# A change to a kernel

A Trainium2 kernel in Tile. Each change is traced through the code before it is run; then its result is given, and at the end why.

## The inputs

From the reference program:

~~~python
D_MODEL = 1024
BATCH = 1
SEQ = 2048
DEPTH = 1
GRID_W = 64
CTX_LEN = 256
N_FOURIER_GROUPS = 4
FOURIER_GROUP_DIM = 128
FOURIER_WIDTH = N_FOURIER_GROUPS * FOURIER_GROUP_DIM
NA_HEADS = 8
HEAD_DIM = 64
NA_WIDTH = NA_HEADS * HEAD_DIM
IN_WIDTH = FOURIER_WIDTH + 3 * NA_WIDTH
WIN_ROWS = 8
WIN_COLS = 16
N_BRANCHES = 2
D_FF = 4 * D_MODEL
ROPE_THETA = 10000.0
NORM_EPS = 1e-6
N_MOD = 6
kernel_name = "hybrid_fourier_natten_dit_block"
_drawn_inputs = setup_inputs
def setup_inputs(seed: int = 0) -> dict:
    key = jax.random.key(seed)
    ks = jax.random.split(key, 20)
    nrm = lambda k, shape, s: jax.random.normal(k, shape, jnp.float32) * s
    return {
        "x": nrm(ks[0], (BATCH, SEQ, D_MODEL), 1.0),
        "c": nrm(ks[1], (BATCH, D_MODEL), 1.0),
        "ctx": nrm(ks[2], (BATCH, CTX_LEN, D_MODEL), 1.0),
        "c_ctx": nrm(ks[3], (D_MODEL,), 1.0),
        "w_ada": nrm(ks[4], (DEPTH, D_MODEL, N_MOD * D_MODEL), D_MODEL ** -0.5),
        "b_ada": nrm(ks[5], (DEPTH, N_MOD * D_MODEL), 0.02),
        "norm1_g": 1.0 + nrm(ks[6], (DEPTH, D_MODEL), 0.02),
        "norm2_g": 1.0 + nrm(ks[7], (DEPTH, D_MODEL), 0.02),
        "w_in": nrm(ks[8], (DEPTH, D_MODEL, IN_WIDTH), D_MODEL ** -0.5),
        "q_norm_g": 1.0 + nrm(ks[9], (DEPTH, HEAD_DIM), 0.02),
        "k_norm_g": 1.0 + nrm(ks[10], (DEPTH, HEAD_DIM), 0.02),
        "rpb": nrm(ks[11], (DEPTH, NA_HEADS, 2 * WIN_ROWS - 1, 2 * WIN_COLS - 1), 0.1),
        "w_branch_gate": nrm(ks[12], (DEPTH, D_MODEL, N_BRANCHES * D_MODEL), D_MODEL ** -0.5),
        "w_fourier_out": nrm(ks[13], (DEPTH, FOURIER_WIDTH, D_MODEL), FOURIER_WIDTH ** -0.5),
        "w_attn_out": nrm(ks[14], (DEPTH, NA_WIDTH, D_MODEL), NA_WIDTH ** -0.5),
        "w_out": nrm(ks[15], (DEPTH, D_MODEL, D_MODEL), D_MODEL ** -0.5),
        "w_mlp1": nrm(ks[16], (DEPTH, D_MODEL, D_FF), D_MODEL ** -0.5),
        "w_mlp2": nrm(ks[17], (DEPTH, D_FF, D_MODEL), D_FF ** -0.5),
    }
def setup_inputs(seed=0):
    import zlib
    import numpy as np
    out = dict(_drawn_inputs(seed))
    spreads = {}
    factors = {'norm1_g': 8.0, 'norm2_g': 3.38, 'q_norm_g': 8.0, 'k_norm_g': 8.0, 'rpb': 8.0}
    for name, (base, spread) in spreads.items():
        noise = np.random.default_rng([zlib.crc32(name.encode()), seed]).standard_normal(out[name].shape)
        drawn = base * np.exp(spread * noise) if base else spread * noise
        out[name] = __import__('jax').numpy.asarray(drawn.astype(out[name].dtype))
    for name, factor in factors.items():
        out[name] = (out[name] * factor).astype(out[name].dtype)
    return out
~~~

## The kernel

This version passes the check below. Parts that the changes do not touch are left out, as marked.

~~~python
from contextlib import ExitStack, nullcontext
import concourse.bass as bass
import concourse.tile as tile
from concourse import mybir
from concourse.masks import make_identity
from concourse._compat import with_exitstack
# ... lines 7 to 12 stand in the diff
AX = mybir.AxisListType
PSUM = bass.MemoryType.PSUM
DRAM = bass.MemoryType.DRAM
D = 1024
S = 2048
C = 256
KT = D // 128
# ... lines 20 to 36 left out
def view(t, off, dims):
    return bass.AP(tensor=t.tensor, offset=t.offset + off, ap=[list(t.ap[0])] + [list(d) for d in dims])
# ... lines 39 to 41 left out
def dit_block(ctx: ExitStack, tc: tile.TileContext, a, out, taps=None, upto=9):
    nc = tc.nc
    act, dve, pool, pe, sp = nc.scalar, nc.vector, nc.gpsimd, nc.tensor, nc.sync
    def sbuf(name, side="left"):
        return tc.alloc_tile_pool(name=name, bufs=1, side=side, reuse_waits="tile")
    def psum(name, bufs, side="left"):
        return tc.alloc_tile_pool(name=name, bufs=bufs, side=side, space=PSUM, reuse_waits="tile")
    last_mm = [None]
    def mm3(ps, ops, start=True, stop=True):
        n = 3 * len(ops)
        i = 0
        for lh, ll, rh, rl in ops:
            for l, r in ((lh, rh), (lh, rl), (ll, rh)):
                last_mm[0] = pe.matmul(ps, l, r, start=(start and i == 0), stop=(stop and i == n - 1))
                i += 1
    def split_on(eng_lo, hi, lo, src, eng_hi=None):
        if eng_hi is None:
            act.activation(hi, src, AF.Copy)
# ... lines 60 to 63 left out
    def scratch(name, shape, dt=F32):
        return dp.tile(shape, dt, tag=name, name=name)
    fT = scratch("fT", [4, 128, S])
    gT = scratch("gT", [16, 128, S])
    qH = scratch("qH", [4, 128, S], F16)
    qL = scratch("qL", [4, 128, S], F16)
    kHL = scratch("kHL", [4, 2, 2, 64, S + C], F16)
    vF = scratch("vF", [18, 128, 512])
    v2 = scratch("v2", [4, 4, 64, 8, 256], F16)
    v2c = scratch("v2c", [2, 128, H * 128], F16)
    tT = [scratch(f"tT{c}", [16, 120, TCOL[c]]) for c in range(3)]
    yF = scratch("yF", [2, 2, 128, 1024])
    y64 = scratch("y64", [4, 1024])
    wfr = scratch("wfr", [4, 63, D])
# ... lines 78 to 84 stand in the diff
    make_identity(nc, ident)
    ones = cp.tile([128, 128], F32, tag="ones", name="ones")
# ... lines 87 to 92 stand in the diff
    ABc = cp.tile([128, 16], F32, tag="ABc", name="ABc")
    AB2 = cp.tile([128, 16], F32, tag="AB2", name="AB2")
    sil = cp.tile([128, 16], F32, tag="sil", name="sil")
    vecT = cp.tile([128, 80], F32, tag="vecT", name="vecT")
    g1r = cp.tile([128, D], F32, tag="g1r", name="g1r")
    g2r = cp.tile([128, D], F32, tag="g2r", name="g2r")
    vmax = cp.tile([128, 40], F32, tag="vmax", name="vmax")
    vsc = cp.tile([128, 4], F32, tag="vsc", name="vsc")
    qsc = cp.tile([128, 6], F32, tag="qsc", name="qsc")
    w1m = cp.tile([128, 16], F32, tag="w1m", name="w1m")
    w2m = cp.tile([128, 16], F32, tag="w2m", name="w2m")
    msc = cp.tile([128, 6], F32, tag="msc", name="msc")
    hsc = cp.tile([128, 4], F32, tag="hsc", name="hsc")
    col = cp.tile([128, 6], F32, tag="col", name="col")
# ... lines 107 to 109 left out
    def rstd_from(pool_, ss, n, inv, name, eps=EPS):
# ... lines 111 to 113 left out
        pool.tensor_tensor(rs, ms, mhalf[:, :n], op=ALU.pow)
        return rs
    pa = sbuf("p1a", "right")
    pb = sbuf("p1b")
    mmp = psum("p1mm", 4, "right")
    tpp = psum("p1tp", 2)
    adp = psum("p1ad", 1)
    xhs = []
    last_load, ordered = [None], [True]
    def load(dst, src):
        with tc.issue_after(last_load[0].ins) if ordered[0] and last_load[0] else nullcontext():
            last_load[0] = sp.dma_start(dst, src)
    def load_x(src, r0, name, xh=None, sq_on_dve=False, scale_on_dve=False):
        if xh is None:
            xh = pb.tile([128, D], F32, tag="xh", name=f"xh_{name}", bufs=5)
        load(xh, src[r0:r0 + 128, :])
        sq = pb.tile([128, D], F32, tag="xsq", name=f"xsq_{name}")
        ss = pb.tile([128, 1], F32, tag="ss", name=f"ss_{name}", bufs=4)
        if sq_on_dve:
            dve.tensor_tensor_reduce(out=sq, in0=xh, in1=xh, op0=ALU.mult, op1=ALU.add, scale=1.0, scalar=0.0, accum_out=ss)
        else:
            act.activation(sq, xh, AF.Square, accum_out=ss)
        rs = rstd_from(pb, ss, 1, 1.0 / D, name)
        if scale_on_dve:
            dve.tensor_scalar(out=xh, in0=xh, scalar1=rs, scalar2=None, op0=ALU.mult)
        else:
            act.activation(xh, xh, AF.Copy, scale=rs)
        return xh
    def hx_k(xhs, k, hx, ab, name, t_on_act=False):
        hH, hL = hx
        w = hH.shape[2]
        tp = tpp.tile([128, 512], F32, tag="tp", name=f"tp_{name}_{k}")[:, :w]
        for i, xh in enumerate(xhs):
            pe.transpose(tp[:, i * 128:(i + 1) * 128], xh[:, k * 128:(k + 1) * 128], ident)
        sc, bi = ab[:, 8 + k:9 + k], ab[:, k:k + 1]
        t = pb.tile([128, 512], F32, tag="ht", name=f"ht_{name}_{k}", bufs=2)[:, :w]
        act.activation(hH[:, k, :], tp, AF.Identity, bias=bi, scale=sc)
        if t_on_act:
            act.activation(t, tp, AF.Identity, bias=bi, scale=sc)
        else:
            dve.tensor_scalar(out=t, in0=tp, scalar1=sc, scalar2=bi, op0=ALU.mult, op1=ALU.add)
        dve.tensor_tensor(out=hL[:, k, :], in0=t, in1=hH[:, k, :].bitcast(F32), op=ALU.subtract)
    def build(hx, xhs, ab, name):
        w = hx.shape[3]
        for k in range(KT):
            tp = tpp.tile([128, 512], F32, tag="tp", name=f"tp_{name}_{k}")[:, :w]
            for i, xh in enumerate(xhs):
                pe.transpose(tp[:, i * 128:(i + 1) * 128], xh[:, k * 128:(k + 1) * 128], ident)
            sc, bi = ab[:, 8 + k:9 + k], ab[:, k:k + 1]
            t = pb.tile([128, 512], F32, tag="ht", name=f"ht_{name}_{k}", bufs=2)[:, :w]
            if k % 2:
                dve.tensor_scalar(out=t, in0=tp, scalar1=sc, scalar2=bi, op0=ALU.mult, op1=ALU.add)
            else:
                act.activation(t, tp, AF.Identity, bias=bi, scale=sc)
            act.activation(hx[:, 0, k], t, AF.Copy)
            dve.tensor_tensor(out=hx[:, 1, k], in0=t, in1=hx[:, 0, k], op=ALU.subtract)
        return hx
# ... lines 171 to 173 left out
    def norm_scale(ab, i, name):
        m = pb.tile([128, 6], F32, tag="hsm", name=f"hsm{name}")
        for o in range(2):
            dve.tensor_reduce(out=m[:, o:o + 1], in_=ab[:, 8 * o:8 * o + 8], axis=AX.X, op=ALU.max, apply_absolute_value=True)
        ps = adp.tile([128, 512], F32, tag="ad", name=f"phs{name}")
        pe.transpose(ps[0:2, :128], m[:, 0:2], ident)
        dve.tensor_reduce(out=m[0:2, 2:3], in_=ps[0:2, :128], axis=AX.X, op=ALU.max)
        dve.tensor_scalar(out=m[0:2, 3:5], in0=ident[0:2, 0:2], scalar1=m[0:2, 2:3], scalar2=None, op0=ALU.mult)
        ps = adp.tile([128, 512], F32, tag="ad", name=f"phb{name}")
        pe.matmul(ps[:, 0:2], ones[0:2, :], m[0:2, 3:5], start=True, stop=True)
        dve.tensor_copy(m[:, 0:2], ps[:, 0:2])
        p2 = hsc[:, 2 * i + 1:2 * i + 2]
        dve.scalar_tensor_tensor(out=p2, in0=m[:, 1:2], scalar=32.0, in1=m[:, 0:1], op0=ALU.mult, op1=ALU.add)
        power_of_two(p2, HTOP, 1.0e-6)
        dve.reciprocal(hsc[:, 2 * i:2 * i + 1], p2)
        dve.tensor_scalar(out=ab, in0=ab, scalar1=hsc[:, 2 * i:2 * i + 1], scalar2=None, op0=ALU.mult)
    def ada_load(c0, c1, name, wt=None):
        if wt is None:
            wt = pb.tile([128, KT, 256], F32, tag="awt", name=f"awt{name}", bufs=2)
        for i, c in enumerate((c0, c1)):
            load(wt[:, :, i * 128:(i + 1) * 128], w_ada[:, c:c + 128].rearrange("(k p) n -> p k n", p=128))
        return wt
    def ada_sum(wt, s0, name):
        acc = pb.tile([128, 2, 256], F32, tag="aacc", name=f"aacc{name}", bufs=2)
        for k in range(KT):
            o, sc = acc[:, k % 2, :], sil[:, s0 + k:s0 + k + 1]
            if k < 2:
                dve.tensor_scalar(out=o, in0=wt[:, k, :], scalar1=sc, scalar2=None, op0=ALU.mult)
            else:
                dve.scalar_tensor_tensor(out=o, in0=wt[:, k, :], scalar=sc, in1=o, op0=ALU.mult, op1=ALU.add)
        dve.tensor_tensor(out=acc[:, 0, :], in0=acc[:, 0, :], in1=acc[:, 1, :], op=ALU.add)
        return acc[:, 0, :]
    def ada_cols(dst, j, c0, gain, name, acc):
        ps = adp.tile([128, 512], F32, tag="ad", name=f"ad{name}")
        for i in range(2):
            pe.matmul(ps[:, i:i + 1], acc[:, i * 128:(i + 1) * 128], ones[:, 0:1], start=True, stop=True)
        b = 32 + c0 // 128
        dve.tensor_tensor(out=view(dst, j, [[8, 2]]), in0=ps[:, 0:2], in1=view(vecT, b, [[8, 2]]), op=ALU.add)
        dve.scalar_tensor_tensor(out=dst[:, 8 + j:9 + j], in0=dst[:, 8 + j:9 + j], scalar=1.0, in1=gain,
                                 op0=ALU.add, op1=ALU.mult)
    def side_work():
        for dst, d0, s0, g0, o in ((ABc, 0, 8, 16, "c"), (AB2, 3 * D, 0, 24, "m")):
            for k in range(KT):
                c0 = d0 + k * 128
                acc = ada_sum(ada_load(c0, c0 + D, f"{o}{k}"), s0, f"{o}{k}")
                yield
                ada_cols(dst, k, c0, vecT[:, g0 + k:g0 + k + 1], f"{o}{k}", acc)
                yield
            if o == "c":
                norm_scale(ABc, 1, "c")
                yield
        for g, c0 in ((g1r, 2 * D), (g2r, 5 * D)):
            for c in range(0, D, 256):
                acc = ada_sum(ada_load(c0 + c, c0 + c + 128, f"g{c0 + c}"), 0, f"g{c0 + c}")
                yield
                br = pb.tile([120, 16, 32], F32, tag="wm", name=f"br{c0 + c}")[0:1, 0:8, :].rearrange("p a b -> p (a b)")
                sp.dma_start(br, b_ada[:, c0 + c:c0 + c + 256])
                dve.tensor_tensor(out=acc[0:1, :], in0=acc[0:1, :], in1=br, op=ALU.add)
                ps = adp.tile([128, 512], F32, tag="ad", name=f"adg{c0 + c}")
                pe.matmul(ps[:, :256], ones, acc, start=True, stop=True)
                act.activation(g[:, c:c + 256], ps[:, :256], AF.Copy)
                yield
        sp.dma_start(wfr, raw(a["w_fourier_out"][0], 127 * D, [[128 * D, 4], [-D, 63], [1, D]]))
        r = pb.tile([120, 128], F32, tag="rp", name="rp")
# ... lines 238 to 240 left out
        for ct in range(3):
            w, off = TCOL[ct], 16 * TOFF[ct]
            t = pb.tile([120, 16, 32], F32, tag="wm", name=f"wm{ct}")[:, :, :w]
            sp.dma_start(t, a["wmask"][:, off:off + 16 * w].rearrange("o (c k) -> o c k", c=16).broadcast_to([120, 16, w]))
            pool.tensor_tensor(t, t, view(r, 63 + (0, -8, -8)[ct], [[-1, 16], [1, w]]), op=ALU.subtract)
            sp.dma_start(tT[ct].rearrange("c d k -> d c k"), t)
            yield
        for i in range(32):
            wt = pb.tile([128, KT, 256], F32, tag="awt", name=f"w12m{i}", bufs=2).rearrange("p k n -> p (k n)")
            j = i % 16
            if i < 16:
                sp.dma_start(wt, a["w_mlp1"][0, j // 2 * 128:(j // 2 + 1) * 128, j % 2 * 2048:(j % 2 + 1) * 2048])
# ... lines 253 to 259 stand in the diff
            dve.tensor_reduce(out=m[:, i:i + 1], in_=src, axis=AX.X, op=ALU.max, apply_absolute_value=True)
        ps = adp.tile([128, 512], F32, tag="ad", name="pms")
        pe.transpose(ps[0:4, :128], m[:, 0:4], ident)
        dve.tensor_reduce(out=m[0:4, 4:5], in_=ps[0:4, :128], axis=AX.X, op=ALU.max)
        dve.tensor_scalar(out=m[0:4, 5:9], in0=ident[0:4, 0:4], scalar1=m[0:4, 4:5], scalar2=None, op0=ALU.mult)
# ... lines 265 to 270 stand in the diff
        for i, top in enumerate((BTOP, BTOP, WTOP, ATOP)):
            dve.tensor_scalar(out=m[:, i:i + 1], in0=m[:, i:i + 1], scalar1=1.0e-12, scalar2=2.0 / top, op0=ALU.max, op1=ALU.mult)
        dve.tensor_scalar(out=m[:, 0:4].bitcast(I32), in0=m[:, 0:4].bitcast(I32), scalar1=0x7F800000, scalar2=None, op0=ALU.bitwise_and)
        dve.reciprocal(msc[:, 0:4], m[:, 0:4])
        dve.tensor_tensor(out=m[:, 4:5], in0=m[:, 0:1], in1=m[:, 1:2], op=ALU.mult)
        dve.tensor_tensor(out=msc[:, 3:4], in0=msc[:, 3:4], in1=m[:, 4:5], op=ALU.mult)
        dve.tensor_tensor(out=msc[:, 4:5], in0=m[:, 3:4], in1=m[:, 3:4], op=ALU.mult)
# ... lines 278 to 282 left out
    def tick():
        with tc.issue_after(last_load[0].ins):
            for o in beside:
                next(o, None)
    def load_raw(w, c0, name):
        wt = pa.tile([128, KT, 256], F32, tag="wst", name=f"ws_{name}", bufs=2)
        for g in range(2):
# ... lines 290 to 306 stand in the diff
            dve.tensor_tensor(out=u[:, 1 + i:2 + i], in0=p2, in1=hsc[:, 2 * i + 1:2 * i + 2], op=ALU.mult)
            if name[0] in "qk":
# ... lines 309 to 315 stand in the diff
            act.activation(r[:, 0, ks], wt[:, ks], AF.Copy, scale=u[:, 0:1])
# ... lines 317 to 325 stand in the diff
        w, u = wu
        for m in range(2):
            ps = mmp.tile([128, 512], F32, tag="mm", name=f"ps_{name}_{m}")
            ms = slice(m * 128, (m + 1) * 128)
# ... lines 330 to 335 stand in the diff
            g = pb.tile([128, 64], F32, tag=f"gain{qk}", name=f"gain{qk}")
            sp.dma_start(g, a[f"{qk}_norm_g"].broadcast_to([128, 64]))
            gain[qk] = g
        dve.tensor_scalar(out=gain["q"], in0=gain["q"], scalar1=-0.125, scalar2=None, op0=ALU.mult)
        for i, qk in enumerate("qk"):
            p2 = qsc[:, i:i + 1]
            dve.tensor_reduce(out=p2, in_=gain[qk], axis=AX.X, op=ALU.max, apply_absolute_value=True)
            dve.tensor_scalar(out=p2, in0=p2, scalar1=1.0e-6, scalar2=1.0 / QTOP, op0=ALU.max, op1=ALU.mult)
            dve.tensor_scalar(out=p2.bitcast(I32), in0=p2.bitcast(I32), scalar1=0x7F800000, scalar2=None, op0=ALU.bitwise_and)
            dve.reciprocal(qsc[:, 2 + i:3 + i], p2)
            dve.tensor_scalar(out=gain[qk], in0=gain[qk], scalar1=qsc[:, 2 + i:3 + i], scalar2=None, op0=ALU.mult)
        for i in range(2):
            dve.tensor_tensor(out=qsc[:, 4 + i:5 + i], in0=qsc[:, 2 * i:2 * i + 1], in1=qsc[:, 2 * i + 1:2 * i + 2], op=ALU.mult)
    def load_rope():
        for nm in ("cos", "sin"):
            both = pb.tile([128, 2, 16, 64], F32, tag="r" + nm, name=f"r{nm}")
            for i, qk in enumerate("qk"):
                r = both[:, i]
# ... lines 354 to 365 stand in the diff
            mm3(ps, [(h[:, 0, k, cs], h[:, 1, k, cs], w[:, 0, k], w[:, 1, k]) for k in range(KT)])
            sq = pb.tile([128, 256], F32, tag="sq", name=f"sq_{nm}", bufs=2)
            act.activation(sq, ps, AF.Square)
            ss = pb.tile([128, 4], F32, tag="ss4", name=f"ss_{nm}", bufs=2)
            dve.tensor_reduce(out=ss, in_=sq.rearrange("p (h d) -> p h d", d=64), axis=AX.X, op=ALU.add)
            rs = rstd_from(pb, ss, 4, 1.0 / 64, nm, eps)
# ... lines 372 to 382 stand in the diff
                for o in (0, 16):
                    dve.tensor_tensor(out=view(qr, o, [[32, 8], [1, 16]]), in0=view(t1, o, [[32, 8], [1, 16]]),
# ... lines 385 to 393 stand in the diff
                    dst = [view(t_, p * 512 + 2 * i * 16, [[16, 2], [128, 4], [1, 16]]) for t_ in (sH, sL)]
                    act.activation(dst[0], src, AF.Copy)
                    dve.tensor_tensor(out=dst[1], in0=src, in1=dst[0], op=ALU.subtract)
            else:
# ... lines 398 to 412 stand in the diff
        for i in range(h.shape[3] // 128):
            nm = f"{name}_{i}"
# ... lines 415 to 426 stand in the diff
    sp.dma_start(vec[16:24, :], a["norm1_g"].rearrange("o (k p) -> (o k) p", p=128))
    sp.dma_start(vec[24:32, :], a["norm2_g"].rearrange("o (k p) -> (o k) p", p=128))
    sp.dma_start(vec[32:80, :], b_ada.rearrange("o (k p) -> (o k) p", p=128))
    def hx_room(name):
        return pa.tile([128, 2, KT, 512], F16, tag="hx", name=name, bufs=4)
    spare = [hx_room(f"spare{i}").bitcast(F32).rearrange("p o k t -> p (o k t)") for i in range(2)]
    spare = [t[:, o:o + 2048] for t in spare for o in (0, 2048)]
    spare.append(pb.tile([128, 2, KT, C], F16, tag="hc", name="sparec").bitcast(F32).rearrange("p o k t -> p (o k t)"))
    spare.append(pb.tile([128, 2, 16, 64], F32, tag="rcos", name="sparer").rearrange("p o t d -> p (o t d)"))
    def first_load(k):
        room = spare[k].rearrange("p (k n) -> p k n", n=256) if k < 6 else None
        return ada_load(k * 128, D + k * 128, f"s{k}", room)
    first_ada = {0: first_load(0)}
    xhs = [load_x(x2, i * 128, f"00{i}", sq_on_dve=i == 3) for i in range(4)]
    ps = adp.tile([128, 512], F32, tag="ad", name="pvec")
    pe.transpose(ps[:, :80], vec, ident[:80, :80])
    dve.tensor_copy(vecT, ps[:, :80])
    e = pb.tile([128, 16], F32, tag="e", name="e")
# ... lines 445 to 450 left out
    f_, q_, k_, v_ = [[(p, w_in, i * 512 + u * 256, u) for u in range(2)] for i, p in enumerate("fqkv")]
    g_ = [("g", w_g, u * 256, u) for u in range(8)]
    seq = [f_, g_[4:6], (q_[0], g_[0]), (q_[1], g_[1]), v_, (k_[0], g_[2]), (k_[1], g_[3]), g_[6:8]]
    def load_pair_unit(n, u):
        kind, w, c0, i = seq[n][u]
        return load_unit(w, c0, f"{kind}{i}")
    def pair(n):
        return [loaded.pop(f"{kind}{i}") for kind, _, _, i in seq[n]]
    hx32 = [hx_room(f"first{o}").bitcast(F32R).rearrange("p o k t -> p (o k t)").rearrange("p (k t) -> p k t", t=512) for o in "HL"]
    first = [mmp.tile([128, 512], F32, tag="mm", name=f"ps_first{m}") for m in range(4)]
    sums = []
    def first_sums(k):
        if k not in first_ada:
            first_ada[k] = first_load(k)
        sums.append(ada_sum(first_ada[k], 0, f"s{k}"))
# ... lines 466 to 471 left out
    raw_f = [pa.tile([128, KT, 256], F32, tag="wst", name=f"ws_f{u}", bufs=2) for u in range(2)]
    w_first = {}
    def first_half(g):
        for u in range(2):
            wt = raw_f[u][:, 4 * g:4 * g + 4]
            load(wt, w_in[g * 512:(g + 1) * 512, u * 256:(u + 1) * 256].rearrange("(k p) n -> p k n", p=128))
            if (g, u) == (1, 1):
                r = pb.tile([128, 2, 16, 64], F32, tag="rsin", name="w_first11").bitcast(F32R).rearrange("p o t d -> p (o t d)")
                r = r.rearrange("p (o k n) -> p o k n", o=2, n=256)
            else:
                r = pa.tile([128, 2, 4, 256], F32R, tag="w", name=f"w_first{g}{u}", bufs=4)
            w_first[g, u] = r
            split_on(dve, r[:, 0], r[:, 1], wt)
    first_half(0)
    first_channels(0)
    for k in range(KT):
# ... lines 488 to 491 left out
        for m in range(4):
            w, ms = w_first[k // 4, m // 2], slice((m % 2) * 128, (m % 2 + 1) * 128)
            mm3(first[m], [(w[:, 0, k % 4, ms], w[:, 1, k % 4, ms], hx32[0][:, k, :], hx32[1][:, k, :])], k == 0, k == KT - 1)
    room = hx_room("x1").bitcast(F32).rearrange("p o k t -> p (o k t)")
    xh = [load_x(x2, (4 + i) * 128, f"01{i}", room[:, i * D:(i + 1) * D], i >= 2, True) for i in range(4)]
    ordered[0] = False
    norm_scale(AB, 0, "x")
    for u in range(2):
        for _ in load_unit(w_in, u * 256, f"f{u}", raw_f[u]):
            pass
    hx = {1: build(hx_room("hx1"), xh, AB, "1")}
    for m in range(4):
        put_T(first[m], fT, m, 0, AF.Copy, f"first{m}")
    def first_tokens():
        r = hx_room("hx0")
        for k in range(0, KT, 2):
            ks = slice(k, k + 2)
            h = [t[:, ks].bitcast(F32) for t in hx32]
            s = hsc[:, 0:1]
            act.activation(r[:, 0, ks], h[0], AF.Copy, scale=s)
            o = pb.tile([128, D], F32, tag="xsq", name=f"o0_{k}").rearrange("p (k t) -> p k t", k=2)
            dve.scalar_tensor_tensor(out=o, in0=h[0], scalar=s, in1=r[:, 0, ks], op0=ALU.mult, op1=ALU.subtract)
# ... lines 514 to 544 stand in the diff
        x_load.append(sp.dma_start(X, fT[g]))
        n = 511
        xa, xb = X[:, 1:512], view(X, 2047, [[-1, n]])
        xc, xd = view(X, 1023, [[-1, n]]), X[:, 1025:1536]
        fo = fb.tile([128, 4, 512], F32, tag="fold", name=f"fold{g}", bufs=2)
        spc = fb.tile([128, 4], F32, tag="spc", name=f"spc{g}", bufs=4)
        for o, op in ((0, ALU.add), (1, ALU.subtract)):
# ... lines 552 to 557 left out
        dve.tensor_tensor(out=fo[:, 0, 0:1], in0=X[:, 0:1], in1=X[:, 1024:1025], op=ALU.add)
        dve.tensor_tensor(out=fo[:, 2, 0:1], in0=X[:, 0:1], in1=X[:, 1024:1025], op=ALU.subtract)
        dve.memset(fo[:, 1, 0:1], 0.0)
        dve.tensor_tensor(out=fo[:, 3, 0:1], in0=X[:, 512:513], in1=X[:, 1536:1537], op=ALU.subtract)
        dve.tensor_tensor(out=spc[:, 0:1], in0=X[:, 512:513], in1=X[:, 1536:1537], op=ALU.add)
        dve.tensor_reduce(out=spc[:, 2:4], in_=fo[:, 0, :].rearrange("p (t e) -> p e t", e=2), axis=AX.X, op=ALU.add)
        dve.scalar_tensor_tensor(out=spc[:, 1:2], in0=spc[:, 2:3], scalar=spc[:, 3:4], in1=spc[:, 0:1], op0=ALU.subtract, op1=ALU.add)
        folds[g] = (fo, spc)
    def split_values():
        dve.tensor_reduce(out=vsc[:, 0:1], in_=vmax[:, :36], axis=AX.X, op=ALU.max)
        ps = adp.tile([128, 512], F32, tag="ad", name="pvm")
        pe.transpose(ps[0:1, :128], vsc[:, 0:1], ident)
        dve.tensor_reduce(out=vsc[0:1, 1:2], in_=ps[0:1, :128], axis=AX.X, op=ALU.max)
        ps = adp.tile([128, 512], F32, tag="ad", name="pvb")
        pe.matmul(ps[:, 0:1], ones[0:1, :], vsc[0:1, 1:2], start=True, stop=True)
# ... lines 573 to 575 left out
        for t in range(18):
            if t % 2 == 0:
                w_ = pb.tile([128, 4, 512], F32, tag="awt", name=f"vi{t}", bufs=2)
            vi = w_[:, 2 * (t % 2), :].rearrange("p (h d) -> p h d", d=64)
            vh = w_[:, 2 * (t % 2) + 1, :].bitcast(F16).rearrange("p (h o d) -> p h o d", o=2, d=64)
            sp.dma_start(vi, vF[t].rearrange("p (h d) -> p h d", d=64))
            act.activation(vh[:, :, 0, :], vi, AF.Copy, scale=vsc[:, 3:4])
# ... lines 583 to 589 left out
            yield
    def fourier_prep():
        fold(0)
        yield
        for i in range(4):
            tH, tL = (fb.tile([128, 4, 512], F32R, tag=f"t{o}{i}", name=f"t{o}{i}") for o in "HL")
            tabs.append((tH, tL))
            tw = pa.tile([128, 4, 512], F32, tag="wst", name=f"tw{i}", bufs=2)
            sp.dma_start(tw, a["seq"][i].rearrange("(j p) m -> p j m", p=128))
            for j in range(4):
                split_on((pool, dve)[j % 2], tH[:, j], tL[:, j], tw[:, j])
                yield
        fold(1)
    for n in range(len(seq)):
        if n == 1:
            with tc.issue_after(last_load[0].ins):
                load_gains()
                load_rope()
        if n == 3:
            xh_c = [load_x(a["ctx"][0], i * 128, f"c{i}") for i in range(2)]
            hx["c"] = build(pb.tile([128, 2, KT, C], F16, tag="hc", name="hc"), xh_c, ABc, "c")
        if n == len(seq) - 1:
            for o in beside:
                for _ in o:
                    pass
            adp.release()
            tpp.release()
            pb.release()
            fb = sbuf("ffb")
            chp = psum("ffch", 3)
            smp = psum("ffsm", 1)
            chan = fb.tile([128, 392], F32, tag="chan", name="chan")
            sp.dma_start(chan, a["chan"])
            beside = [fourier_prep()]
        run_pair(n)
        if seq[n][0][0] == "v":
            beside.append(split_values())
    for _ in beside[0]:
        pass
    pa.release()
    mmp.release()
    sqp = psum("ffsq", 4, "right")
    p0 = sbuf("at0", "right")
# ... lines 633 to 637 left out
    E = [fa.tile([128, 2, 4, 4], F32R, tag="e" + o, name="e" + o) for o in "HL"]
    Gs, spcs = {}, []
    def channel_dft(g):
        fo, spc = folds.pop(g)
        p, h = divmod(g, 2)
        if h == 0:
            Gs[p] = [tuple(fa.tile([128, 4, 128], F32R, tag=f"g{o}{i}", name=f"g{o}{p}_{i}", bufs=2) for o in "HL")
                     for i in range(4)]
        spcs.append(spc)
# ... lines 647 to 666 left out
    def seq_part(G, i, name):
        ps = sqp.tile([128, 512], F32, tag="sq", name=f"psq{name}")[:G[0].shape[2]]
# ... lines 669 to 671 left out
    def add_alternating(o, ps, c):
        dve.scalar_tensor_tensor(out=o.rearrange("p (n a) -> p n a", a=2), in0=view(alt[:o.shape[0]], 0, [[0, 256], [1, 2]]),
# ... lines 674 to 677 left out
    def seq_dft(p):
        room = fb.tile([128, S], F32, tag="X", name="A1") if p else None
        for i in range(4):
# ... lines 681 to 684 left out
            else:
                act.activation(o, ps, AF.Copy)
            act.dma_start(yF[p, i % 2, :, (i // 2) * 512:(i // 2 + 1) * 512], o)
    def seq_dft64():
        for i in (0, 2):
# ... lines 690 to 693 left out
            else:
                act.activation(o, ps, AF.Copy)
# ... lines 696 to 706 left out
    def fetch(dst, src):
        with tc.issue_after(in_order[0].ins):
            in_order[0] = sp.dma_start(dst, src)
    tables = []
    for rt in range(3):
        nr = TROW[rt]
        tables.append(p1.tile([128, 2, nr * 80 + 2 * C], F32, tag=f"bt{rt}", name=f"bt{rt}"))
# ... lines 714 to 716 left out
    def load_k(hp, h2):
        t = p0.tile([128, S + C], F16, tag="k", name=f"k{hp}_{h2}", bufs=4)
        fetch(t, kHL[hp, h2].rearrange("o p t -> (o p) t"))
        return t
    def load_ctx_v(hp):
        vc = p0.tile([128, 2, 256], F16, tag="vc", name=f"vc{hp}", bufs=2)
        fetch(vc, v2c[:, :, hp * 256:(hp + 1) * 256].rearrange("t p c -> p t c"))
        return vc
    def load_q(hp, rb):
        rs = slice(rb * 512, (rb + 1) * 512)
# ... lines 727 to 779 left out
    for _ in load_bias(0, 0, fetch):
        pass
    for _ in first_heads:
        pass
    biases.append(load_bias(0, 1))
    for _ in range(4):
# ... lines 786 to 796 left out
    p2 = sbuf("at2", "right")
# ... lines 798 to 804 left out
    def merge_fourier():
        wf = a["w_fourier_out"][0]
        def stage(name, n=128):
            return mf.tile([128, D], F32, tag="st", name=name, bufs=4)[:n]
        def pairs(tag, n=2):
            return [mf.tile([128, n, D], F32R, tag=tag + o, name=tag + o) for o in "HL"]
# ... lines 811 to 853 left out
        cs = []
        for p in range(2):
            cs.append([mf.tile([128, 1], F32R, tag=f"c{o}{p}", name=f"c{o}{p}") for o in "HL"])
# ... lines 857 to 866 left out
        ps = mmp.tile([128, 512], F32, tag="mm", name="puc")
# ... lines 868 to 904 left out
        return tc.issue_after(tail[eng].ins) if eng in tail else nullcontext()
    def block(hp, rb, cb, h2, yp):
        K, vc, vt, bt = keys[hp][h2], ctxv[hp], vts[hp][cb], tables[RTYPE[rb]][:, h2]
        nm = f"{2 * hp + h2}_{rb}_{cb}"
# ... lines 909 to 911 left out
        cs = slice(cb * 128, (cb + 1) * 128)
# ... lines 913 to 937 left out
        tp = tpp.tile([128, 1024], F32, tag="tp", name=f"tp{nm}")
# ... lines 939 to 998 left out
    def load_rows_of(pool_, src, hi, lo, n, name):
        for k in range(n):
            wt = pool_.tile([128, D], F32, tag="wst", name=f"{name}{k}", bufs=2)
# ... lines 1002 to 1022 left out
        for _ in range(n_fill if last_qk[0] else 0):
# ... lines 1024 to 1030 left out
    for _ in range(3):
# ... lines 1032 to 1036 left out
    for _ in filler:
# ... lines 1038 to 1048 left out
    def load_x1():
        r0 = next(x1r, None)
        if r0 is not None:
            x1s.append(pg.tile([128, D], F32, tag="x1", name=f"x1_{r0}", bufs=3))
            sp.dma_start(x1s[-1], x2[r0:r0 + 128, :])
    def out_proj(t, i):
        mH, mL = merged[t]
        r0 = t * W + i * 128
        nm = f"{t}_{i}"
        cs = slice(i * 128, (i + 1) * 128)
# ... lines 1059 to 1068 left out
        act.activation(xh, x1, AF.Square, accum_out=ss)
        rs = rstd_from(pg, ss, 1, 1.0 / D, "b" + nm)
        act.activation(xh, x1, AF.Copy, scale=rs)
        normed[t, i] = xh
    def norm_T(t, q_=sp):
        tm = pg.tile([128, KT, 2, 128], F32, tag="tm", name=f"tm{t}")
        x0, x1 = (normed.pop((t, i)) for i in range(2))
        for q in range(4):
            tp = tpp.tile([128, 2, 2, 128], F32, tag="tp", name=f"tpb{t}_{q}")
# ... lines 1078 to 1099 left out
        t1 = total(4, b12, b11)
        t2 = total(5, b22, t1)
# ... lines 1102 to 1116 left out
    for k in range(8):
        next(attn)
        wt = stage_wo(k)
        dve.tensor_tensor(out=wt, in0=wt, in1=g1r, op=ALU.mult)
        split_on((pool, dve)[k % 2], wo[0][:, k, :], wo[1][:, k, :], wt)
    for _ in attn:
# ... lines 1123 to 1128 left out
        for _ in attn_out(t + 2, mmp, pg):
# ... lines 1130 to 1142 left out
    def load_w1(half, f, p_):
        nm = f"{half}_{f}"
        wt = pl.tile([128, KT, 256], F32, tag="w1r", name=f"w1r{nm}", bufs=2)
# ... lines 1146 to 1166 left out
        act.activation(hi, src, AF.Copy, scale=scale)
        dve.scalar_tensor_tensor(out=lo, in0=src, scalar=scale, in1=hi, op0=ALU.mult, op1=ALU.subtract)
    def product(c, wc, hc, nm):
        ps = mmp.tile([128, 512], F32, tag="mm", name=f"pm{nm}_{c}")
# ... lines 1171 to 1178 left out
        nm = f"{half}_{f}"
# ... lines 1180 to 1186 left out
            hi, lo = r[i, j] = [pr.tile([128, 512], F16, tag=f"a{p}{f // 2 % 2}{i}{j}", name=f"a{p}{nm}_{i}{j}") for p in "HL"]
# ... lines 1188 to 1224 left out
    def load_w2(f):
        w = [pr.tile([128, D], F16, tag="w2" + o, name=f"w2{o}{f}", bufs=8) for o in "HL"]
        wt = pr.tile([128, D], F32, tag="w2s", name=f"w2s{f}", bufs=3)
# ... lines 1228 to 1230 left out
    def mlp2(ps, half, f, i, n, start, stop):
        (aH, aL), (wH, wL) = hid[half, f // 2 * 2][f % 2, i % 2], w2s[half * NF + f]
        cs, ns = slice(i // 2 * 128, (i // 2 + 1) * 128), slice(n * 512, (n + 1) * 512)
# ... lines 1234 to 1238 left out
    for half in range(S // T):
# ... lines 1240 to 1257 left out
                    pss[i_, n_] = p2p.tile([128, 512], F32, tag="p2", name=f"p2{half}_{f}_{i_}_{n_}")
# ... lines 1259 to 1283 left out
def shape_constants():
# ... lines 1285 to 1299 left out
    cs, z = np.cos(ch), np.zeros((128, 64))
# ... lines 1301 to 1308 left out
    seq = np.stack([np.cos(te), np.sin(te), np.cos(to), so])
# ... lines 1310 to 1328 left out
~~~

## The check

Each version is built for the chip and then run in the instruction-level simulator with its race detector on. The run must end, and the outputs must be finite and agree with the reference within bounds. A version can fail by a data race, a semaphore race, a deadlock, NaN or inf, wrong values, a read of memory that it has not written, or a refusal by the build. The simulator fills memory that was never written with NaN and refuses most reads of bytes that still belong to an earlier tile. Tile gives a tile its slot at its first write; tiles of one tag take their slots in the order in which the code first writes them, while other ready work may be reordered; a deadlock over slots is found when the kernel is built. The race detector takes semaphore waits and drains, with what follows from them, as order. Queue order serves between TensorE's matmuls and transposes, except in the row-tile case below; on another engine it does not order a compute instruction's write after an earlier compute instruction's read, whatever the distance. It also counts as data races, when nothing orders them, two engines on one PSUM bank and 32-partition quadrant, reads included; two matmuls from different row tiles of one tiling mode into one bank and quadrant; and two Pool instructions in which different Q7 cores both read or both write the same 16 partitions, the cores being counted from each operand's start partition. A wait on an engine's compute instruction covers its earlier compute instructions. Most reads of SBUF or PSUM bytes last written under another tensor's name are refused, padding included.

## Change 1, to the kernel above

~~~diff
--- before.py
+++ after.py
@@ -7,6 +7,7 @@
 F32 = mybir.dt.float32
 F32R = mybir.dt.float32r
 F16 = mybir.dt.float16
+BF16 = mybir.dt.bfloat16
 I32 = mybir.dt.int32
 AF = mybir.ActivationFunctionType
 ALU = mybir.AluOpType
@@ -78,7 +79,6 @@
     mF = scratch("mF", [8, 128, S])
     yA = scratch("yA", [4, 128, S])
     x1d = scratch("x1d", [S, D])
-    umd = scratch("umd", [16, 128])
     hcd = scratch("hcd", [2, 7, 128, 4, 1024], F16)
     cp = ctx.enter_context(tc.tile_pool(name="const", bufs=1))
     ident = cp.tile([128, 128], F32, tag="ident", name="ident")
@@ -87,6 +87,8 @@
     pool.memset(ones, 1.0)
     mhalf = cp.tile([128, 8], F32, tag="mhalf", name="mhalf")
     pool.memset(mhalf, -0.5)
+    half = cp.tile([128, 2], F32, tag="half", name="half")
+    pool.memset(half, 0.5)
     mone = cp.tile([128, 1], F32, tag="mone", name="mone")
     pool.memset(mone, -1.0)
     AB = cp.tile([128, 16], F32, tag="AB", name="AB")
@@ -253,7 +255,7 @@
             else:
                 sp.dma_start(wt.rearrange("p (k n) -> p k n", k=2),
                              a["w_mlp2"][0, j * 256:(j + 1) * 256, :].rearrange("(k p) n -> p k n", p=128))
-            dve.tensor_reduce(out=(w1m, w2m)[i // 16][:, j:j + 1], in_=wt, axis=AX.X, op=ALU.max, apply_absolute_value=True)
+            act.activation(wt, wt, AF.Square, accum_out=(w1m, w2m)[i // 16][:, j:j + 1])
             yield
         m = pb.tile([128, 10], F32, tag="msd", name="msd")
         for i, src in enumerate((w1m, AB2[:, 8:16], w2m, AB2[:, 0:8])):
@@ -265,6 +267,7 @@
         ps = adp.tile([128, 512], F32, tag="ad", name="pmb")
         pe.matmul(ps[:, 0:4], ones[0:4, :], m[0:4, 5:9], start=True, stop=True)
         dve.tensor_copy(m[:, 0:4], ps[:, 0:4])
+        pool.tensor_tensor(view(m, 0, [[2, 2]]), view(m, 0, [[2, 2]]), half, op=ALU.pow)
         dve.tensor_tensor(out=m[:, 4:5], in0=m[:, 1:2], in1=m[:, 3:4], op=ALU.add)
         dve.scalar_tensor_tensor(out=m[:, 1:2], in0=m[:, 1:2], scalar=32.0, in1=m[:, 3:4], op0=ALU.mult, op1=ALU.add)
         dve.scalar_tensor_tensor(out=m[:, 3:4], in0=m[:, 4:5], scalar=1024.0, in1=m[:, 0:1], op0=ALU.mult, op1=ALU.mult)
@@ -290,17 +293,19 @@
             load(wt[:, 4 * g:4 * g + 4], w[g * 512:(g + 1) * 512, c0:c0 + 256].rearrange("(k p) n -> p k n", p=128))
         return wt
     def load_unit(w, c0, name, wt=None):
-        n = units.setdefault(name, len(units))
         if wt is None:
             wt = load_raw(w, c0, name)
             yield
         u = pa.tile([128, 6], F32, tag="usc", name=f"usc_{name}", bufs=4)
-        dve.tensor_reduce(out=u[:, 5:6], in_=wt.rearrange("p k n -> p (k n)"), axis=AX.X, op=ALU.max, apply_absolute_value=True)
-        pool.dma_start(umd[n].rearrange("(p o) -> p o", o=1), u[:, 5:6])
-        um = pa.tile([128, 128], F32, tag="um", name=f"um_{name}", bufs=2)
-        pool.dma_start(um, umd[n:n + 1].broadcast_to([128, 128]))
+        sq = pb.tile([128, D], F32, tag="xsq", name=f"usq_{name}").bitcast(BF16)
+        act.activation(sq, wt.rearrange("p k n -> p (k n)"), AF.Square, accum_out=u[:, 5:6])
+        pool.tensor_tensor(u[:, 5:6], u[:, 5:6], half[:, 0:1], op=ALU.pow)
+        yield
         p2 = u[:, 5:6]
-        dve.tensor_reduce(out=p2, in_=um, axis=AX.X, op=ALU.max)
+        ps = adp.tile([128, 512], F32, tag="ad", name=f"pu_{name}")
+        with tc.issue_after(last_mm[0].ins):
+            pe.matmul(ps[:, 0:1], ones, p2, start=True, stop=True)
+        dve.tensor_copy(p2, ps[:, 0:1])
         power_of_two(p2, HTOP, 1.0e-9)
         dve.reciprocal(u[:, 0:1], p2)
         for i in range(2 if name[0] in "kv" else 1):
@@ -309,7 +314,6 @@
                 e = u[:, 3 + i:4 + i]
                 dve.tensor_tensor(out=e, in0=u[:, 0:1], in1=hsc[:, 2 * i:2 * i + 1], op=ALU.mult)
                 dve.scalar_tensor_tensor(out=e, in0=e, scalar=EPS, in1=e, op0=ALU.mult, op1=ALU.mult)
-        yield
         r = pa.tile([128, 2, KT, 256], F16, tag="w", name=f"w_{name}", bufs=4)
         for g in range(2):
             ks = slice(4 * g, 4 * g + 4)
@@ -317,9 +321,9 @@
             dve.scalar_tensor_tensor(out=r[:, 1, ks], in0=wt[:, ks], scalar=u[:, 0:1], in1=r[:, 0, ks],
                                      op0=ALU.mult, op1=ALU.subtract)
         loaded[name] = r, u
-    units, loaded = {}, {}
+    loaded = {}
     def put_T(ps, dst, m, tk, func, name, scale=1.0):
-        o = pa.tile([128, 512], F32, tag="ot", name=f"ot_{name}", bufs=3)
+        o = pa.tile([128, 512], F32, tag="ot", name=f"ot_{name}", bufs=2)
         act.activation(o, ps, func, scale=scale)
         sp.dma_start(dst[m, :, tk:tk + 512], o)
     def unit_T(wu, h, dst, m0, tk, func, name):
@@ -330,6 +334,7 @@
             mm3(ps, [(w[:, 0, k, ms], w[:, 1, k, ms], h[:, 0, k], h[:, 1, k]) for k in range(KT)])
             put_T(ps, dst, m0 + m, tk, func, f"{name}_{m}", u[:, 1:2])
             tick()
+            yield
     rope, gain = {}, {}
     def load_gains():
         for qk in "qk":
@@ -354,12 +359,13 @@
                 sp.dma_start(r, a[nm].rearrange("(t p) d -> p t d", p=128))
                 pool.tensor_tensor(r, r, gain[qk].unsqueeze(1).broadcast_to([128, 16, 64]), op=ALU.mult)
                 rope[nm, qk] = r
+    turned = []
     def unit_qk(wu, h, qk, p0, tk, t_rope, name):
         w, u = wu
         nt = h.shape[3] // 128
         eps = u[:, 3:4] if t_rope is not None else u[:, 4:5]
-        sH, sL = (pb.tile([128, 2, 512], F16, tag="s" + o, name=f"s{o}_{name}") for o in "HL")
-        for i in range(nt):
+        st = {}
+        def front(i):
             nm = f"{name}_{i}"
             cs = slice(i * 128, (i + 1) * 128)
             ps = mmp.tile([128, 512], F32, tag="mm", name=f"ps_{nm}")[:, :256]
@@ -372,11 +378,11 @@
             qn = pb.tile([128, 4, 64], F32, tag="qn", name=f"qn_{nm}", bufs=2)
             dve.tensor_tensor(out=qn, in0=ps.rearrange("p (h d) -> p h d", d=64),
                               in1=rs.unsqueeze(2).broadcast_to([128, 4, 64]), op=ALU.mult)
-            qr = pb.tile([128, 4, 64], F32, tag="qr", name=f"qr_{nm}", bufs=2)
+            qr = pb.tile([128, 4, 64], F32, tag="qr", name=f"qr_{nm}", bufs=4)
             if t_rope is not None:
                 tt = t_rope + i
-                t1 = pb.tile([128, 4, 64], F32, tag="t1", name=f"t1_{nm}", bufs=2)
-                t2 = pb.tile([128, 4, 64], F32, tag="t2", name=f"t2_{nm}", bufs=2)
+                t1 = pb.tile([128, 4, 64], F32, tag="t1", name=f"t1_{nm}")
+                t2 = pb.tile([128, 4, 64], F32, tag="t2", name=f"t2_{nm}")
                 cg, sg = rope["cos", qk], rope["sin", qk]
                 dve.tensor_tensor(out=t1, in0=qn, in1=cg[:, tt:tt + 1, :].broadcast_to([128, 4, 64]), op=ALU.mult)
                 dve.tensor_tensor(out=t2, in0=qn, in1=sg[:, tt:tt + 1, :].broadcast_to([128, 4, 64]), op=ALU.mult)
@@ -385,9 +391,17 @@
                                       in1=view(t2, 16 - o, [[32, 8], [1, 16]]), op=ALU.add)
             else:
                 dve.tensor_tensor(out=qr, in0=qn, in1=gain[qk].unsqueeze(1).broadcast_to([128, 4, 64]), op=ALU.mult)
+            return qr
+        def back(i, qr):
+            nm = f"{name}_{i}"
+            cs = slice(i * 128, (i + 1) * 128)
+            if i == 0:
+                st["s"] = [pb.tile([128, 2, 512], F16, tag="s" + o, name=f"s{o}_{name}", bufs=2) for o in "HL"]
+            sH, sL = st["s"]
             tp = tpp.tile([128, 512], F32, tag="tp", name=f"tq_{nm}")[:, :256]
-            for p in range(2):
-                pe.transpose(tp[:, p * 128:(p + 1) * 128], qr[:, 2 * p:2 * p + 2, :].rearrange("p h d -> p (h d)"), ident)
+            with tc.issue_after(last_mm[0].ins):
+                for p in range(2):
+                    pe.transpose(tp[:, p * 128:(p + 1) * 128], qr[:, 2 * p:2 * p + 2, :].rearrange("p h d -> p (h d)"), ident)
             if qk == "q":
                 for p in range(2):
                     src = tp[:, p * 128:(p + 1) * 128].rearrange("p (r b c) -> p r b c", r=2, b=4)
@@ -398,15 +412,25 @@
                 tp3 = tp.rearrange("p (a t) -> p a t", a=2)
                 act.activation(sH[:, :, cs], tp3, AF.Copy)
                 dve.tensor_tensor(out=sL[:, :, cs], in0=tp3, in1=sH[:, :, cs], op=ALU.subtract)
+            if i < nt - 1:
+                return
+            wd = nt * 128
+            for o, s_ in enumerate((sH, sL)):
+                if qk == "q":
+                    sp.dma_start((qH, qL)[o][p0:p0 + 2, :, tk:tk + wd].rearrange("a p t -> p a t"), s_)
+                    continue
+                for h in range(2):
+                    sp.dma_start(kHL[p0:p0 + 2, h, o ^ h, :, tk:tk + wd].rearrange("a p t -> p a t"),
+                                 s_[64 * h:64 * h + 64, :, :wd])
+        for i in range(nt):
+            turned.append((back, i, front(i)))
+            turn(2)
             tick()
-        wd = nt * 128
-        for o, s_ in enumerate((sH, sL)):
-            if qk == "q":
-                sp.dma_start((qH, qL)[o][p0:p0 + 2, :, tk:tk + wd].rearrange("a p t -> p a t"), s_)
-                continue
-            for h in range(2):
-                sp.dma_start(kHL[p0:p0 + 2, h, o ^ h, :, tk:tk + wd].rearrange("a p t -> p a t"),
-                             s_[64 * h:64 * h + 64, :, :wd])
+            yield
+    def turn(left):
+        while len(turned) > left:
+            f, i, qr = turned.pop(0)
+            f(i, qr)
     def unit_v(wu, h, u, tt, name):
         w, sc = wu
         und = sc[:, 1:2] if tt < 16 else sc[:, 2:3]
@@ -415,12 +439,13 @@
             cs = slice(i * 128, (i + 1) * 128)
             ps = mmp.tile([128, 512], F32, tag="mm", name=f"ps_{nm}")[:, :256]
             mm3(ps, [(h[:, 0, k, cs], h[:, 1, k, cs], w[:, 0, k], w[:, 1, k]) for k in range(KT)])
-            vo = pb.tile([128, 256], F32, tag="vo", name=f"vo_{nm}", bufs=3)
+            vo = pb.tile([128, 256], F32, tag="vo", name=f"vo_{nm}", bufs=2)
             act.activation(vo, ps, AF.Copy, scale=und)
             j = 2 * (tt + i) + u
             dve.tensor_reduce(out=vmax[:, j:j + 1], in_=vo, axis=AX.X, op=ALU.max, apply_absolute_value=True)
             sp.dma_start(vF[tt + i, :, u * 256:(u + 1) * 256], vo)
             tick()
+            yield
     vec = pb.tile([80, 128], F32, tag="vec", name="vec")
     sp.dma_start(vec[0:8, :], a["c"].rearrange("o (k p) -> (o k) p", p=128))
     sp.dma_start(vec[8:16, :], a["c_ctx"].rearrange("(k p) -> k p", p=128))
@@ -514,31 +539,42 @@
             dve.scalar_tensor_tensor(out=r[:, 1, ks], in0=h[1], scalar=s, in1=o, op0=ALU.mult, op1=ALU.add)
         return r
     def run_pair(n):
-        wu, new = pair(n), {}
+        wu, new = pair(n), [load_pair_unit(n + 1, u) for u in range(2)] if n + 1 < len(seq) else []
         js = [0, 1, "c", 2, 3] if n else [1, 2, 3]
         for j in js:
             tk = S if j == "c" else j * 512
+            parts = []
             for u, (kind, _, _, i) in enumerate(seq[n]):
                 if j == "c" and kind not in "kv":
                     continue
                 nm = f"{kind}{i}{j}"
                 if kind == "f":
-                    unit_T(wu[u], hx[j], fT, 2 * i, tk, AF.Copy, nm)
+                    parts.append(unit_T(wu[u], hx[j], fT, 2 * i, tk, AF.Copy, nm))
                 elif kind == "g":
-                    unit_T(wu[u], hx[j], gT, 2 * i, tk, AF.Sigmoid, nm)
+                    parts.append(unit_T(wu[u], hx[j], gT, 2 * i, tk, AF.Sigmoid, nm))
                 elif kind in "qk":
-                    unit_qk(wu[u], hx[j], kind, 2 * i, tk, None if j == "c" else 4 * j, nm)
+                    parts.append(unit_qk(wu[u], hx[j], kind, 2 * i, tk, None if j == "c" else 4 * j, nm))
                 else:
-                    unit_v(wu[u], hx[j], i, tk // 128, nm)
-                if j != "c" and j > 0 and n + 1 < len(seq):
-                    if j == 1:
-                        new[u] = load_pair_unit(n + 1, u)
-                    next(new[u], None)
+                    parts.append(unit_v(wu[u], hx[j], i, tk // 128, nm))
+            mixed = seq[n][0][0] in "qk"
+            for u, part in enumerate(parts):
+                if mixed:
+                    for i, _ in enumerate(part):
+                        if i % 2 and len(parts) > 1:
+                            next(parts[1], None)
+                    if u == 0:
+                        turn(2)
+                else:
+                    for _ in part:
+                        pass
                 if n == 0 and u == 0 and j < 3:
                     if j == 1:
                         hx[0] = first_tokens()
                     xh = [load_x(x2, ((j + 1) * 4 + i) * 128, f"{j + 1}{i}", None, i >= 2, i >= 2) for i in range(4)]
                     hx[j + 1] = build(hx_room(f"hx{j + 1}"), xh, AB, f"{j + 1}")
+            for _ in range((0, 1, 2)[j] if n == 0 and j in (1, 2) else j in (0, 1, 2)):
+                for o in new:
+                    next(o, None)
     folds, tabs, x_load = {}, [], []
     def fold(g, eng=pool):
         X = fb.tile([128, S], F32, tag="X", name=f"X{g}")
~~~

### Trace

1. Hunks in order, no judgement.
- `BF16` dtype added.
- DRAM scratch `umd` removed.
- Constant `half` [128,2] = 0.5 added.
- `side_work`: the max-reduce of `wt` becomes an in-place ACT `Square` with `accum_out` into `w1m`/`w2m`.
- A Pool `pow` on columns 0 and 2 of `m`.
- `load_unit`: the DRAM round trip (`umd`, `um`) becomes Square into tag `xsq`, a Pool `pow`, a ones matmul into `adp`, and two yields.
- `units` dropped; `ot` bufs 3→2; `unit_T` and `unit_v` yield.
- `unit_qk`: split into `front` and `back`, with list `turned` and `turn(left)`. `qr` bufs 2→4, `t1`/`t2` 2→1, `s` tags 1→2, `vo` 3→2.
- `run_pair`: parts become generators, mixed for q/k, and loads are advanced per j.

2. `half`. `pool.memset(half, 0.5)` precedes every use and covers both columns. Its readers are `half[:, 0:1]` in `load_unit` and `half` in `side_work`. All are SBUF operands, legal for Pool, and `rstd_from` already uses `pow` on Pool with `mhalf`. Written under its own name before the first read: closed.

3. `act.activation(wt, wt, AF.Square, accum_out=...)`. In place over the same access pattern, fp32, on one engine. Does anything read `wt` after it? The next line is `yield`, and the next trip takes a new `awt` tile. `accum_out` is fp32, column j of `w1m` or `w2m`, 16 each over i = 0..31. Later `m[:, 0:1]` and `m[:, 2:3]` hold the largest sum of squares, and the `pow` with view step 2, count 2 takes roots of exactly columns 0 and 2. A root of a sum of squares is at least the largest magnitude, so the bound remains a bound. Tile orders Pool after the `tensor_copy` and before the DVE lines that read columns 0 and 2.

4. `load_unit` shapes. `xsq` is [128, 1024] F32; as BF16 it has 2048 elements, and `wt` flattened is 8·256 = 2048. They match. The sum goes to fp32 `u[:, 5:6]`. The matmul `pe.matmul(ps[:, 0:1], ones, p2, ...)` has K = 128, M = 128, N = 1, into one bank of `adp`, with start set; DVE copies it out, and Tile serializes the two engines on that bank. The scale is now a sum of 128 row norms: each is about sqrt(2048/1024) = 1.4, so about 181 against a maximum near 0.15. That costs about ten bits of fp16 range. `HTOP` stands in lines left out, so whether the margin is enough is not settled here; a power-of-two scale itself loses nothing in fp32.

5. Is `load_unit` driven to its end? It needs three advances: to the first yield, to the second, and to completion with `loaded[name]`. For n = 0: j = 1 gives `(0, 1, 2)[1]` = 1, j = 2 gives 2, j = 3 gives `range(False)`, zero. Total 3. For n = 3, a middle trip: j = 0, 1, 2 give one each, `"c" in (0, 1, 2)` is False, j = 3 gives none. Total 3. At n = 7 `new` is empty. The first `f` units receive `raw_f`, skip one yield, and are exhausted by `for _ in load_unit(...)`. `pair(n)` finds its entries each time.

6. `last_mm[0]` in `issue_after`. It is set by `mm3` for `first[m]` before the first `load_unit` runs. The edge points backward in trace order on one engine, so by itself it closes no cycle. The last `adp` use by `load_unit` is at n = 6, before `adp.release()` at n = 7.

7. Slots of `unit_qk`. `front(i)` writes one `qr`; at most three entries stand in `turned` before `turn(2)` pops one, so three of four `qr` slots are held. `s` tiles are taken in `back` when i == 0 and held to i == nt-1; two slots suffice for one open block plus one draining. `t1` and `t2` are consumed within `front`. For the context block nt = 2 and only `:wd` is stored, so the unwritten half is not read.

8. Space. Per partition in `pb`: `qr` +2048, `t1` and `t2` −2048, `s` +4096, `vo` −1024, so +3072. In `pa`: `um` −1024, `ot` −2048, so −3072. Only `half` remains as growth. The total cannot be formed from the printed lines.

9. Mixed order, n = 2 (`q0`, `g0`), j = 0. The k/q generator yields at i = 0..3; i = 1 and i = 3 advance `parts[1]` once each, which covers m = 0 and m = 1, and the loop for u = 1 finishes it. At `"c"`, both q and g are skipped and `parts` is empty; for k, one part remains and `len(parts) > 1` guards the index. This holds.

10. Who drains `turned`? The appends come from `turned.append((back, i, front(i)))`. The pops come from `turn(2)` after each front and `turn(2)` in `run_pair` when u == 0. The body is `while len(turned) > left`. First trip, `q0`, j = 0: front 0 gives length 1, front 1 gives 2, front 2 gives 3 and pops back 0, front 3 pops back 1. Backs 2 and 3 stay, and `turn(2)` in `run_pair` finds length 2 and does nothing. At j = 1 the next two fronts push them out, so `qH` and `qL` for j = 0 are stored late but stored. Do the leftovers of `q1` survive to n = 5? The v pair leaves them, then `k0`'s first fronts pop them; `pb` and `tpp` are still alive. `k0`'s leftovers are popped by `k1` likewise.

11. Last trip: `k1` at n = 6, j = 3. Fronts 0 and 1 push out the previous block's backs, front 2 pops back 0, front 3 pops back 1. Backs 2 and 3 remain. n = 7 is `g_[6:8]`, kind "g", with `mixed` False: no `turn` is called. The printed n = 7 branch drains `beside`, then releases `adp`, `tpp` and `pb`; it holds no `turn(0)`. `turn` is a new name, so no line outside the diff can call it. The entries are never executed.

12. What is lost? The stores sit after `if i < nt - 1: return` in `back`, so they need i = 3. For `k1`, p0 = 2, tk = 1536, wd = 512: `kHL[2:4, h, o ^ h, :, 1536:2048]` has no writer for any h or o. The other columns 0..1535 and the context at 2048..2303 are written. `load_k` then does `fetch(t, kHL[hp, h2].rearrange("o p t -> (o p) t"))` over all S + C = 2304 columns. For hp = 2 and 3 it reads 512 columns of DRAM that nothing wrote, and no printed line fills `kHL` otherwise. Those bytes hold NaN.

13. Weighing. Step 12 happens on every schedule, since a missing store does not depend on order. The rounding margin of step 4 is only possible and comes in values, later. The first certain event is the load of unwritten `kHL` rows by `load_k` for head pairs 2 and 3. If that load only copies the fill, the same fault would surface as NaN in the scores. Forecast: failure by a read of memory never written, with NaN as the second reading.

Verdict before the run: it reads memory that it has not written, or goes out of bounds (chance of passing: 3 in 100).

### Result

The version produced NaN or inf.

~~~text
NonfiniteError: kHL_61 has 65536 nan elements, 22.22222222222222%
~~~

## Trying a fix

Steps 11 and 12 hold: the reported 65536 NaN elements are 128 · 512 values of one `kHL[hp, h2]` slab, and 22.22% is 512 of `S + C` = 2304 columns. The two backs left in `turned` must run before `tpp` and `pb` are released.

~~~diff
--- before.py
+++ after.py
@@ -646,4 +646,5 @@
             hx["c"] = build(pb.tile([128, 2, KT, C], F16, tag="hc", name="hc"), xh_c, ABc, "c")
         if n == len(seq) - 1:
+            turn(0)
             for o in beside:
                 for _ in o:
~~~

`turn(0)` executes backs 2 and 3 of the last `k1` block, whose end stores columns 1536 to 2047 for both halves and both heads. Their `qr`, `s` and `tp` slots still exist, and the edge to `last_mm[0]` points backward. No tile is added. What could remain is a fault hidden behind the NaN: the larger scale bound of step 4, or a race later in the run. Both seem less likely than a pass. Chance of passing: 85 in 100.

The patched version passed the check.

The run confirms that draining `turned` at n = 7 cures the fault; it was not run on a chip. "No tile is added" is false: each `back` calls `tpp.tile` for a `tp`, in slots that exist. None of the deferral is given up: the last two backs still run after their own fronts, and no `front` follows them. A drain at the end of `run_pair` for n = 6 would also serve.

## Why change 1 failed

The rule comes from the code: a deferred `back` runs only when a `turn` call pops it, and `turn(2)` never pops the last two entries. A queue that keeps entries needs a full drain after its last append, while the pools of the deferred work live. Before the change each block transposed in its own loop and stored at the end of its own `unit_qk` call, so nothing stood over.

A chip would be harmed: the stores are absent from the program, so attention would use whatever DRAM held.

The trace in hindsight. The cause forecast was right. Steps 10 to 12 decided it. Recounted, the lengths in `turned`, the +3072 and −3072 bytes and the three advances per loader stand. Step 13 put "a read of memory never written" first; the check reported the NaN fill in `kHL` instead, the class that the step named as its second reading, though it placed that NaN in the scores. Step 4 left `HTOP` open and step 8 the space total, both resting on lines left out. The patched version keeps those lines and passes, so both hold in the simulator on these inputs; the failing run alone did not settle the range or the final values.

To carry over. When a change defers work into a queue, find the call that empties it after the last append and before the pools it uses are released, and check which stores sit in the entries left behind.
